# A change to a kernel

A Trainium2 kernel in Tile for eight cores. Each change is traced through the code before it is run; then its result is given, and at the end why.

## The inputs

From the reference program:

~~~python
D_MODEL = 1024
BATCH = 1
SEQ = 1024
DEPTH = 2
DEC_BATCH = 1
DEC_SEQ = 512
PAST_LEN = 128
GRID_W = 64
Q_BLOCK = 128
EPS = 1e-6
ROPE_THETA = 10000.0
NEG_INF = -1e30
A_HEADS = 8
A_HEAD_DIM = 64
DILATED_CONFIGS = ((128, 1), (512, 4), (2048, 16))
MLA_HEADS = 8
MLA_Q_RANK = 256
MLA_KV_RANK = 128
MLA_NOPE_DIM = 64
MLA_ROPE_DIM = 32
MLA_V_DIM = 64
C_HEADS = 16
C_KV_HEADS = 4
C_HEAD_DIM = 64
A_WIDTH = A_HEADS * A_HEAD_DIM
B_WIDTH = MLA_HEADS * MLA_V_DIM
AB_WIDTH = A_WIDTH + B_WIDTH
SPLIT_AB = list(np.cumsum([A_WIDTH, A_WIDTH, A_WIDTH, MLA_Q_RANK, MLA_KV_RANK, MLA_ROPE_DIM]))
IN_AB = 3 * A_WIDTH + MLA_Q_RANK + MLA_KV_RANK + MLA_ROPE_DIM + AB_WIDTH
C_WIDTH = C_HEADS * C_HEAD_DIM
C_KV_WIDTH = C_KV_HEADS * C_HEAD_DIM
SPLIT_C = list(np.cumsum([C_WIDTH, C_KV_WIDTH, C_KV_WIDTH]))
IN_C = C_WIDTH + 2 * C_KV_WIDTH + C_WIDTH
N_EVEN_LAYERS = (DEPTH + 1) // 2
N_ODD_LAYERS = DEPTH // 2
kernel_name = "hybrid_dilated_mla_axial_gqa_encoder"
def setup_float32(seed: int = 0) -> dict:
    key = jax.random.key(0)
    ks = jax.random.split(key, 16)
    def w(k, shape, fan_in):
        return jax.random.normal(k, shape, jnp.float32) * (fan_in ** -0.5)
    def gain(k, shape):
        return 1.0 + 0.05 * jax.random.normal(k, shape, jnp.float32)
    return {
        "x_prompt": jax.random.normal(ks[0], (BATCH, SEQ, D_MODEL), jnp.float32),
        "x_sample": jax.random.normal(ks[1], (DEC_BATCH, DEC_SEQ, D_MODEL), jnp.float32),
        "norm_pre": gain(ks[2], (DEPTH, D_MODEL)),
        "norm_post": gain(ks[3], (DEPTH, D_MODEL)),
        "w_in_ab": w(ks[4], (N_EVEN_LAYERS, D_MODEL, IN_AB), D_MODEL),
        "mla_q_norm": gain(ks[5], (N_EVEN_LAYERS, MLA_Q_RANK)),
        "w_uq": w(ks[6], (N_EVEN_LAYERS, MLA_Q_RANK, MLA_HEADS * (MLA_NOPE_DIM + MLA_ROPE_DIM)), MLA_Q_RANK),
        "mla_kv_norm": gain(ks[7], (N_EVEN_LAYERS, MLA_KV_RANK)),
        "w_ukv": w(ks[8], (N_EVEN_LAYERS, MLA_KV_RANK, MLA_HEADS * (MLA_NOPE_DIM + MLA_V_DIM)), MLA_KV_RANK),
        "w_out_ab": w(ks[9], (N_EVEN_LAYERS, AB_WIDTH, D_MODEL), AB_WIDTH),
        "w_in_c": w(ks[10], (N_ODD_LAYERS, D_MODEL, IN_C), D_MODEL),
        "c_q_norm": gain(ks[11], (N_ODD_LAYERS, C_HEAD_DIM)),
        "c_k_norm": gain(ks[12], (N_ODD_LAYERS, C_HEAD_DIM)),
        "w_out_c": w(ks[13], (N_ODD_LAYERS, C_WIDTH, D_MODEL), C_WIDTH),
    }
def setup_float32(seed=0):
    import zlib
    import numpy as np
    out = dict(_drawn_inputs(seed))
    spreads = {}
    factors = {'mla_q_norm': 3.33}
    for name, (base, spread) in spreads.items():
        noise = np.random.default_rng([zlib.crc32(name.encode()), seed]).standard_normal(out[name].shape)
        drawn = base * np.exp(spread * noise) if base else spread * noise
        out[name] = __import__('jax').numpy.asarray(drawn.astype(out[name].dtype))
    for name, factor in factors.items():
        out[name] = (out[name] * factor).astype(out[name].dtype)
    return out
def setup_inputs():
    return {k: jnp.asarray(v).astype(jnp.bfloat16) for k, v in setup_float32(0).items()}
~~~

## The kernel

This version passes the check below.

~~~python
import contextlib
import numpy as np
import concourse.bass as bass
import concourse.tile as tile
from concourse import mybir
F32, BF16, F16, I32 = mybir.dt.float32, mybir.dt.bfloat16, mybir.dt.float16, mybir.dt.int32
AF = mybir.ActivationFunctionType
ALU = mybir.AluOpType
AX = mybir.AxisListType
GROUPS = [list(range(8))]
EPS = 1e-6
SHARD = ("core_a", "core_b", "hbm")
TOK = ((0, 128), (128, 64))
WARM = 10
def input_shard_spec():
    return {
        "x_prompt": (None, SHARD, None),
        "x_sample": (None, SHARD, None),
    }
def _tables():
    fr = 10000.0 ** (-np.arange(16) / 16.0)
    rope = np.zeros((8, 128, 576), np.float32)
    dist = np.zeros((8, 128, 3, 1280), np.float16)
    p = np.arange(128)
    for c in range(8):
        for t, pos in enumerate((128 * c + p, 64 * c + p)):
            o = 192 * t
            ang = pos[:, None] * fr[None]
            cs, sn = np.cos(ang), np.sin(ang)
            rope[c, :, o + 0 : o + 32] = np.concatenate([cs, cs], 1)
            rope[c, :, o + 32 : o + 64] = np.concatenate([-sn, sn], 1)
            cc, ss = [], []
            for q in (pos // 64, pos % 64):
                a = q[:, None] * fr[None]
                cc += [np.cos(a), np.cos(a)]
                ss += [-np.sin(a), np.sin(a)]
            rope[c, :, o + 64 : o + 128] = np.concatenate(cc, 1)
            rope[c, :, o + 128 : o + 192] = np.concatenate(ss, 1)
        pos = np.concatenate([128 * c + p, 64 * c + p[:64]])
        ang = fr[:, None] * pos[None]
        cs, sn = np.cos(ang), np.sin(ang)
        rope[c, :, 384:576] = np.concatenate([np.ones((64, 192)), cs, cs, -sn, sn], 0)
        kp = 128 * np.arange(8)[None, :] + p[:, None]
        dp = kp[:, :, None] - (128 * c + np.arange(128))[None, None]
        ks = (64 * (p // 16) + p % 16)[:, None] + 16 * np.arange(4)[None]
        ds = ks[:, :, None] - (64 * c + np.arange(64))[None, None]
        d = np.abs(np.concatenate([dp.reshape(128, 1024), ds.reshape(128, 256)], 1))
        mult = (d <= 64).astype(int) + ((d % 4 == 0) & (d <= 256)) + (d % 16 == 0)
        dist[c, :, 0] = -d
        dist[c, :, 1] = mult
        dist[c, :, 2] = np.where(mult > 0, np.log(np.maximum(mult, 1)), -60000.0)
    return rope, dist
class Net:
    def __init__(self, tc, ins, outs, safe):
        self.tc, self.nc, self.ins, self.outs, self.safe = tc, tc.nc, ins, outs, safe
        self.n = 0
        self.par = 0
    def nm(self, s):
        self.n += 1
        return f"{'f' if self.safe else 'k'}{s}_{self.n}"
    def sb(self, shape, dt, tag, bufs=1):
        return self.pool.tile(shape, dt, name=self.nm(tag), tag=tag, bufs=bufs)
    def pb(self, shape=(128, 512), dt=F32):
        return self.psum.tile(list(shape), dt, name=self.nm("b"), tag="b", bufs=4)
    def ps(self):
        return self.psum.tile([128, 1024], F32, name=self.nm("s"), tag="s", bufs=2)
    def acopy(self, out, in_, scale=None):
        if scale is None:
            self.nc.scalar.copy(out, in_)
        else:
            self.nc.scalar.activation(out, in_, AF.Copy, scale=scale)
    def vcopy(self, out, in_, scale=None):
        if scale is None:
            self.nc.vector.tensor_copy(out, in_)
        else:
            self.nc.vector.tensor_scalar(out, in_, scale, None, op0=ALU.mult)
    def filler(self, n):
        z = self.ps()
        for i in range(2 * n):
            self.mm(z[:, 0:256], self.zlhs, self.zrhs)
    def mm(self, out, lhsT, rhs, start=True, stop=True):
        self.nc.tensor.matmul(out, lhsT=lhsT, rhs=rhs, start=start, stop=stop)
    def rstd(self, ms, n, eps=EPS):
        nc = self.nc
        rows = ms.shape[0]
        t = self.sb([rows, n], F32, f"rs_t{n}", 2)
        r = self.sb([rows, n], F32, f"rs_r{n}", 4)
        nc.vector.tensor_scalar(t[:], ms, eps, None, op0=ALU.add)
        nc.gpsimd.tensor_tensor(out=r[:], in0=t[:], in1=self.neghalf[:rows, :n], op=ALU.pow)
        return r
    def regroup(self, out, in_):
        self.nc.gpsimd.tensor_copy(
            out.rearrange("p j (r i) -> p j r i", r=8), in_.rearrange("p r (j i) -> p j r i", j=4)
        )
    @contextlib.contextmanager
    def exchange(self, outs, stream=None):
        with self.tc.collective(
            replica_groups=GROUPS, shared_outs=outs, sems=len(outs), stream=self.nm(stream) if stream else None
        ) as cc:
            i = iter(range(len(outs)))
            def send(out, in_, pattern="R p f -> S p R f"):
                k = next(i)
                inc = cc.remote_dma_broadcast_einops(out, in_, remote_sem=cc.sems[k], repeat=pattern)
                sent = cc.last_trigger
                cc.wait_inc(cc.sems[k], inc, acquire=[out])
                return sent
            yield send
    def after(self, dma, trigger):
        self.tc.add_manual_dep(
            dma.ins, trigger.ins.name,
            mybir.DependencyInfo(mybir.DependencyClass.Sync, mybir.DependencyReason.DATA), reason="send first",
        )
    def expo(self, S, groups, nk, nq, scale=1.0, bias=None):
        nc = self.nc
        P = self.sb([128, 1024], BF16, "P", 3 if self.safe else 4)
        if not self.safe:
            if bias is None:
                nc.scalar.activation(P[:], S[:], AF.Exp, scale=scale)
            else:
                h, o, w, zc = bias
                nc.scalar.activation(P[:], S[:], AF.Exp, scale=scale, accum_out=self.zraw[:, zc : zc + 1])
                pv = P[:].rearrange("p (g k) -> p g k", g=groups)
                nc.vector.tensor_tensor(out=pv, in0=pv, in1=self.E[:, h : h + groups, o : o + w], op=ALU.mult)
            return P
        sb = self.sb([128, 1024], F32, "safe_s", 1)
        nc.vector.tensor_scalar(sb[:], S[:], scale, None, op0=ALU.mult)
        if bias is not None:
            h, o, w, zc = bias
            for g in range(groups):
                b = self.sb([128, 1024], F32, "safe_b", 1)
                nc.vector.scalar_tensor_tensor(
                    b[:, :w], in0=self.dist[:, 0, o : o + w], scalar=float(2.0 ** -(h + g + 1)),
                    in1=self.dist[:, 2, o : o + w], op0=ALU.mult, op1=ALU.add,
                )
                v = sb[:, g * w : (g + 1) * w]
                nc.vector.tensor_tensor(out=v, in0=v, in1=b[:, :w], op=ALU.add)
        for g in range(groups):
            v = sb[:, g * nk * nq : (g + 1) * nk * nq].rearrange("p (k q) -> p k q", k=nk)
            mk = self.sb([128, nq], F32, "safe_mk", 1)
            nc.vector.tensor_reduce(mk[:], v.rearrange("p k q -> p q k"), axis=AX.X, op=ALU.max)
            mt = self.pb()
            nc.tensor.transpose(mt[:nq, :128], mk[:], self.ident32[:])
            m = self.sb([nq, 1], F32, "safe_m", 1)
            nc.vector.tensor_reduce(m[:], mt[:nq, :128], axis=AX.X, op=ALU.max)
            dg = self.sb([nq, nq], F32, "safe_dg", 1)
            nc.vector.tensor_scalar(dg[:], self.ident32[:nq, :nq], m[:, 0:1], None, op0=ALU.mult)
            mb = self.pb()
            nc.tensor.matmul(mb[:, :nq], lhsT=self.ones32[:nq, :], rhs=dg[:], start=True, stop=True)
            mbs = self.sb([128, nq], F32, "safe_mb", 1)
            nc.vector.tensor_copy(mbs[:], mb[:, :nq])
            nc.vector.tensor_tensor(
                out=v, in0=v, in1=mbs[:].unsqueeze(1).to_broadcast([128, nk, nq]), op=ALU.subtract
            )
        nc.scalar.activation(P[:], sb[:], AF.Exp)
        return P
    def normalize(self, o, z, out, zsave=None, gate=None):
        nc = self.nc
        rows, h = z.shape[0], z.shape[1]
        rz = self.sb([rows, h], F32, "rz", 4)
        nc.vector.reciprocal(rz[:], z)
        if gate is not None:
            nc.vector.tensor_scalar(rz[:], rz[:], gate[0], None, op0=ALU.mult)
        nc.vector.tensor_tensor(
            out=out, in0=o, in1=rz[:].unsqueeze(2).to_broadcast([rows, h, 64]), op=ALU.mult
        )
        if gate is not None:
            nc.vector.tensor_tensor(out=out, in0=out, in1=gate[1], op=ALU.mult)
        if zsave is not None:
            nc.vector.tensor_copy(zsave, z)
    def attend(self, units, hooks={}):
        wait = []
        for u, (score, ex, weighted) in enumerate(units):
            S = self.ps()
            score(S)
            P = self.expo(S, **ex)
            if u in hooks:
                hooks[u]()
            wait.append((weighted, P))
            if len(wait) > 2:
                f, p = wait.pop(0)
                f(p)
        for f, p in wait:
            f(p)
    def prompt_units(self, heads, kT, q, v, dst, scale, zs, bias=False, gate=None):
        st = {}
        def unit(i, h):
            def score(S):
                for R in range(8):
                    self.mm(S[:, R * 128 : R * 128 + 128], kT(h, R), q(h))
            def weighted(P):
                if i == 0:
                    st["o"] = self.pb((128, len(heads), 65))
                o = st["o"]
                for R in range(8):
                    self.mm(o[:, i, :], P[:, R * 128 : R * 128 + 128], v(h, R), R == 0, R == 7)
                if i == len(heads) - 1:
                    self.normalize(o[:, :, 0:64], o[:, :, 64], dst, zs, gate)
            ex = dict(groups=1, nk=8, nq=128, scale=scale, bias=(h, 0, 1024, h) if bias else None)
            return score, ex, weighted
        return [unit(i, h) for i, h in enumerate(heads)]
    def sample_unit(self, heads, kT, q, v, dst, scale, zs, bias=None, gate=None):
        def score(S):
            for i, h in enumerate(heads):
                for j in range(4):
                    self.mm(S[:, (i * 4 + j) * 64 : (i * 4 + j) * 64 + 64], kT(h, j), q(h))
        def weighted(P):
            o = self.pb((128, 4, 65))
            for i, h in enumerate(heads):
                for j in range(4):
                    self.mm(o[:64, i, :], P[:, (i * 4 + j) * 64 : (i * 4 + j) * 64 + 64], v(h, j), j == 0, j == 3)
            self.normalize(o[:64, :, 0:64], o[:64, :, 64], dst, zs, gate)
        ex = dict(groups=4, nk=4, nq=64, scale=scale, bias=bias and (heads[0], 1024, 256, bias))
        return score, ex, weighted
    def out_mm(self, yT, w, t, halves=(0, 1), wide=True, ks=range(8), ys=None, ends=(0, 7)):
        o, n = TOK[t]
        if ys is None:
            s = self.ps() if wide else None
            ys = [s[:, half * 512 : half * 512 + 512] if wide else self.pb()[:] for half in halves]
        for y, half in zip(ys, halves):
            for k in ks:
                self.mm(y[:n, :], yT[:, k, o : o + n], w[:, k, half * 512 : half * 512 + 512], k == ends[0], k == ends[1])
        return ys
    def out_norm(self, ys, gpost, xs, t, msx=None, wide=False):
        nc = self.nc
        n = TOK[t][1]
        ss = self.sb([n, 2], F32, f"oss{t}")
        tts = []
        def square(half):
            jk = self.sb([128, 512], BF16, "jk")
            nc.scalar.activation(
                jk[:n, :], ys[half][:n, :], AF.Square, scale=1024.0 ** -0.5, accum_out=ss[:, half : half + 1]
            )
        def gain(half):
            tt = self.sb([128, 512], BF16, "th", 2)
            nc.vector.tensor_tensor(
                out=tt[:n, :], in0=ys[half][:n, :], in1=gpost[:n, half * 512 : half * 512 + 512], op=ALU.mult
            )
            tts.append(tt)
        for f, half in ((square, 0), (square, 1), (gain, 0), (gain, 1)) if wide else ((square, 0), (gain, 0), (square, 1), (gain, 1)):
            f(half)
        ms = self.sb([n, 1], F32, f"oms{t}")
        nc.vector.scalar_tensor_tensor(ms[:], in0=ss[:, 0:1], scalar=EPS, in1=ss[:, 1:2], op0=ALU.add, op1=ALU.add)
        r = self.sb([n, 1], F32, f"orr{t}")
        nc.gpsimd.tensor_tensor(out=r[:], in0=ms[:], in1=self.neghalf[:n, 0:1], op=ALU.pow)
        def add():
            for half in range(2):
                cs = slice(half * 512, half * 512 + 512)
                nc.vector.scalar_tensor_tensor(
                    xs[t][:, cs], in0=tts[half][:n, :], scalar=r[:, 0:1], in1=xs[t][:, cs], op0=ALU.mult, op1=ALU.add
                )
        def squares():
            for half in range(2):
                jk = self.sb([128, 512], BF16, "jk")
                nc.scalar.activation(
                    jk[:n, :], xs[t][:, half * 512 : half * 512 + 512], AF.Square, scale=1024.0 ** -0.5,
                    accum_out=msx[:, half : half + 1],
                )
        return add, squares
    def run(self, tabs, flag_out=None):
        engines = {
            mybir.EngineType.PE, mybir.EngineType.Activation, mybir.EngineType.DVE, mybir.EngineType.Pool,
            mybir.EngineType.SP,
        }
        with self.tc.manual_schedule(engines=engines):
            self.body(tabs, flag_out)
    def body(self, tabs, flag_out):
        nc, tc, ins = self.nc, self.tc, self.ins
        rope_d, dist_d = tabs
        sb, mm = self.sb, self.mm
        wab, wc = ins["w_in_ab"][0], ins["w_in_c"][0]
        xs = [sb([128, 1024], BF16, "xp"), sb([64, 1024], BF16, "xs")]
        nc.sync.dma_start(out=xs[0][:], in_=ins["x_prompt"][0])
        nc.sync.dma_start(out=xs[1][:], in_=ins["x_sample"][0])
        def wslab(w, ap, c0, c1, after=None):
            d = nc.sync.dma_start(out=w, in_=ap.rearrange("(k p) c -> p k c", p=128)[:, :, c0:c1])
            if after is not None:
                self.after(d, after)
        def gload(eng, dst, src):
            eng.dma_start(out=dst, in_=src.rearrange("(k p) -> p k", p=128), allow_slow_non_contiguous=True)
        gcol = sb([128, 4, 8], BF16, "gcol")
        warm = sb([128, 1], F32, "warm")
        nc.vector.memset(warm[:], 0.0)
        nc.scalar.activation(warm[:], warm[:], AF.Exp)
        gload(nc.scalar, gcol[:, 0, :], ins["norm_pre"][0])
        w_lat = sb([128, 8, 416], BF16, "w8")
        wslab(w_lat[:], wab, 1536, 1952)
        wukv = sb([128, 8, 128], BF16, "wukv")
        nc.scalar.dma_start(out=wukv[:], in_=ins["w_ukv"][0].rearrange("p (h c) -> p h c", h=8))
        gload(nc.scalar, gcol[:, 2, 2:3], ins["mla_kv_norm"][0])
        gload(nc.scalar, gcol[:, 2, 0:2], ins["mla_q_norm"][0])
        pid = nc.sync.partition_id()
        rope = sb([128, 576], F32, "rope")
        nc.sync.dma_start(out=rope[:], in_=rope_d[bass.ds(pid, 1)].rearrange("c p f -> p (c f)"))
        self.dist = sb([128, 3, 1280], F16, "dist") if self.safe else sb([128, 2, 1280], F16, "gMk")
        nd = 3 if self.safe else 2
        nc.sync.dma_start(
            out=self.dist[:], in_=dist_d[bass.ds(pid, 1)].rearrange("c p t f -> p (c t) f")[:, 0:nd, :]
        )
        w_qkv = sb([128, 3, 8, 512], BF16, "w24")
        w_qa, w_ka, w_va = (w_qkv[:, i] for i in range(3))
        wslab(w_ka, wab, 512, 1024)
        wuq = sb([128, 2, 768], BF16, "wuq")
        nc.sync.dma_start(out=wuq[:], in_=ins["w_uq"][0].rearrange("(k p) c -> p k c", p=128))
        wslab(w_va, wab, 1024, 1536)
        self.neghalf = sb([128, 32], F32, "neghalf")
        nc.gpsimd.memset(self.neghalf[:], -0.5)
        self.ident32 = sb([128, 128], F32, "ident32" if self.safe else "latn0")
        nc.gpsimd.memset(self.ident32[:], 0.0)
        nc.gpsimd.affine_select(
            out=self.ident32[:], in_=self.ident32[:], compare_op=ALU.not_equal, fill=1.0, base=0,
            pattern=[[-1, 128]], channel_multiplier=1,
        )
        self.ident = ident = sb([128, 128], BF16, "ident")
        nc.gpsimd.tensor_copy(ident[:], self.ident32[:])
        krpad = sb([128, 2, 128], BF16, "krpad")
        nc.vector.memset(krpad[:], 0.0)
        qTp = sb([128, 8, 192], BF16, "qTp")
        nc.vector.memset(qTp[:], 0.0)
        self.ones = sb([128, 1], BF16, "ones")
        nc.vector.memset(self.ones[:], 1.0)
        if self.safe:
            self.ones32 = sb([128, 128], F32, "ones32")
            nc.vector.memset(self.ones32[:], 1.0)
        zall = sb([128, 2, 16], F32, "zall")
        nc.vector.memset(zall[:], 1.0)
        self.zraw = sb([128, 10], F32, "zraw")
        nc.vector.memset(self.zraw[:], 1.0)
        sendMk = sb([64, 8, 192], BF16, "sendM")
        sendMv = sb([128, 8, 65], BF16, "sendMv")
        sendR = sb([128, 192], BF16, "sendR")
        sendK = sb([128, 1288], BF16, "sendK")
        sendKv = sendK[:, 768:1288].rearrange("p (h c) -> p h c", h=8)
        sendVs = sb([64, 16, 65], BF16, "sendVs")
        for v in (sendMv[:], sendKv, sendVs[:]):
            nc.vector.memset(v[:, :, 64:65], 1.0)
        wgk = sb([128, 8, 128], BF16, "wgk")
        wg = sb([128, 8, 64], BF16, "wg")
        gM = sb([128, 16448], BF16, "gM")
        gMk = gM[:, 0:12288].rearrange("p (r h q) -> p r h q", r=8, h=8)
        gMv = gM[:, 12288:16448].rearrange("p (r h c) -> p r h c", r=8, h=8)
        gR = sb([128, 8, 192], BF16, "gR")
        gK = sb([128, 8, 1288], BF16, "gK")
        gVs = sb([128, 4, 1040], BF16, "gVs")
        zs = sb([128, 256], BF16, "junk")
        nc.gpsimd.memset(zs[:], 0.0)
        self.zlhs, self.zrhs = zs[:, 0:128], zs[:]
        self.filler(WARM)
        hT = sb([128, 8, 192], BF16, "hT")
        gc32 = sb([128, 4, 8], F32, "gc32")
        xn, rr = [], []
        for t, (o, n) in enumerate(TOK):
            ss = sb([n, 1], F32, f"hss{t}")
            h = sb([n, 1024], BF16, f"xn{t}")
            nc.scalar.activation(h[:], xs[t][:], AF.Square, scale=1024.0 ** -0.5, accum_out=ss[:])
            rr.append(self.rstd(ss[:], 1))
            xn.append(h)
        nc.gpsimd.memset(wgk[:, :, 64:128], 0.0)
        nc.scalar.copy(gc32[:, 2, 0:3], gcol[:, 2, 0:3])
        self.acopy(wgk[:, :, 0:64], wukv[:, :, 0:64], gc32[:, 2, 2:3])
        self.acopy(wg[:], wukv[:, :, 64:128], gc32[:, 2, 2:3])
        tps = []
        for t, (o, n) in enumerate(TOK):
            nc.vector.tensor_scalar(xn[t][:], xs[t][:], rr[t][:, 0:1], None, op0=ALU.mult)
            tp = self.pb((128, 8, 128), BF16)
            for k in range(8):
                nc.tensor.transpose(tp[:, k, :n], xn[t][:, k * 128 : (k + 1) * 128], ident[:n, :n])
            tps.append(tp)
        if not self.safe:
            self.E = sb([128, 8, 1280], BF16, "wE")
        def bias_exp(*hs):
            for h in hs:
                if not self.safe:
                    nc.scalar.activation(self.E[:, h, :], self.dist[:, 0, :], AF.Exp, scale=float(2.0 ** -(h + 1)))
        def bias_mult(*hs):
            for h in hs:
                if not self.safe:
                    nc.vector.tensor_tensor(out=self.E[:, h, :], in0=self.E[:, h, :], in1=self.dist[:, 1, :], op=ALU.mult)
        lps = []
        for t, (o, n) in enumerate(TOK):
            nc.vector.tensor_tensor(
                out=hT[:, :, o : o + n], in0=tps[t][:, :, :n], in1=gcol[:, 0, :].unsqueeze(2).to_broadcast([128, 8, n]),
                op=ALU.mult,
            )
            lp = self.pb()
            lps.append(lp)
            for k in range(8):
                mm(lp[:n, :416], hT[:, k, o : o + n], w_lat[:, k, 0:416], k == 0, k == 7)
        ckvT = sb([128, 192], BF16, "ckvT")
        cqT = sb([128, 2, 192], BF16, "cqT")
        def ka_pair(m, cp):
            kp = self.pb((128, 2, 192))
            for i in range(2):
                for k in range(8):
                    mm(kp[:, i, :], w_ka[:, k, (m + i) * 128 : (m + i + 1) * 128], hT[:, k, :], k == 0, k == 7)
            cp(sendK[:, m * 192 : (m + 2) * 192], kp[:].rearrange("p a b -> p (a b)"))
        rs = []
        for t, (o, n) in enumerate(TOK):
            lp = lps[t]
            ss = sb([n, 2], F32, f"lss{t}")
            jk = sb([128, 512], BF16, "jk")
            nc.scalar.activation(jk[:n, 0:128], lp[:n, 256:384], AF.Square, scale=128.0 ** -0.5, accum_out=ss[:, 1:2])
            nc.scalar.activation(jk[:n, 128:384], lp[:n, 0:256], AF.Square, scale=1.0 / 16.0, accum_out=ss[:, 0:1])
            rs.append(self.rstd(ss[:], 2))
            t1 = sb([n, 32], F32, f"kr1{t}")
            t2 = sb([n, 32], F32, f"kr2{t}")
            rp = rope[:n, 192 * t : 192 * t + 192]
            nc.vector.tensor_tensor(out=t1[:], in0=lp[:n, 384:416], in1=rp[:, 0:32], op=ALU.mult)
            nc.vector.tensor_tensor(out=t2[:, 0:16], in0=lp[:n, 400:416], in1=rp[:, 32:48], op=ALU.mult)
            nc.vector.tensor_tensor(out=t2[:, 16:32], in0=lp[:n, 384:400], in1=rp[:, 48:64], op=ALU.mult)
            nc.vector.tensor_tensor(
                out=krpad[:n, t, 64:128].rearrange("p (a b) -> p a b", a=2), in0=t1[:].unsqueeze(1).to_broadcast([n, 2, 32]),
                in1=t2[:].unsqueeze(1).to_broadcast([n, 2, 32]), op=ALU.add,
            )
        bias_exp(0)
        lns = []
        for t, (o, n) in enumerate(TOK):
            ln = sb([n, 384], BF16, f"latn{t}")
            nc.vector.tensor_scalar(ln[:, 256:384], lps[t][:n, 256:384], rs[t][:, 1:2], None, op0=ALU.mult)
            nc.scalar.activation(ln[:, 0:256], lps[t][:n, 0:256], AF.Copy, scale=rs[t][:, 0:1])
            lns.append(ln)
        wuqx = sb([128, 2, 8, 128], BF16, "wuqx")
        wuqh = wuq[:].rearrange("p k (h c) -> p k h c", h=8)
        def uq_columns(k):
            for d0, s0, n in ((0, 0, 96), (96, 80, 16), (112, 64, 16)):
                self.vcopy(wuqx[:, k, :, d0 : d0 + n], wuqh[:, k, :, s0 : s0 + n], gc32[:, 2, k : k + 1])
        uq_columns(0)
        ka_pair(0, self.acopy)
        for t, (o, n) in enumerate(TOK):
            ln = lns[t]
            tp = self.pb((128, 4, 128), BF16)
            nc.tensor.transpose(tp[:, 0, :n], ln[:, 256:384], ident[:n, :n])
            nc.tensor.transpose(tp[:, 1, :n], krpad[:n, t, :], ident[:n, :n])
            for k in range(2):
                nc.tensor.transpose(tp[:, 2 + k, :n], ln[:, k * 128 : (k + 1) * 128], ident[:n, :n])
            nc.vector.tensor_copy(ckvT[:, o : o + n], tp[:, 0, :n])
            nc.vector.tensor_copy(sendR[64:128, o : o + n], tp[64:128, 1, :n])
            nc.scalar.copy(cqT[:, :, o : o + n], tp[:, 2:4, :n])
        gMkf = gMk[0:64].rearrange("p r h q -> p r (h q)")
        gMvf = gMv.rearrange("p r h c -> p r (h c)")
        qmT = sb([128, 8, 192], BF16, "qmT")
        with self.exchange([gR[64:128], gMvf, gMkf, gK[:], gVs[:]]) as send:
            send(gR[64:128], sendR[64:128])
            for t, (o, n) in enumerate(TOK):
                vp = self.pb()
                mm(vp[:n, :], ckvT[:, o : o + n], wg[:].rearrange("p h c -> p (h c)"))
                dst = sendMv[:] if t == 0 else sendVs[:, 0:8]
                (self.acopy, self.vcopy)[t](dst[:, :, 0:64], vp[:n, :].rearrange("p (h c) -> p h c", h=8))
            sentV = send(gMvf, sendMv[:].rearrange("p h c -> p (h c)"))
            for m in range(0, 8, 2):
                kp = self.pb((128, 2, 192))
                for i in range(2):
                    mm(kp[:, i, :], wgk[:, m + i, :], ckvT[:])
                (self.acopy, self.vcopy)[m // 2 % 2](sendMk[:, m : m + 2, :], kp[0:64])
            sentK = send(gMkf, sendMk[:].rearrange("p h q -> p (h q)"))
            uq_columns(1)
            bias_exp(1, 2)
            for m in range(0, 8, 2):
                qp = self.pb((128, 2, 192))
                for i in range(2):
                    for k in range(2):
                        mm(qp[:, i, :], wuqx[:, k, m + i, :], cqT[:, k, :], k == 0, k == 1)
                nc.vector.tensor_tensor(
                    out=qmT[:, m : m + 2, :], in0=qp[:], in1=rope[:, 384:576].unsqueeze(1).to_broadcast([128, 2, 192]),
                    op=ALU.mult,
                )
            ka_pair(2, self.acopy)
            bias_exp(3, 4)
            for t, (o, n) in enumerate(TOK):
                vp = self.pb()
                for k in range(8):
                    mm(vp[:n, :], hT[:, k, o : o + n], w_va[:, k, :], k == 0, k == 7)
                dst = sendKv if t == 0 else sendVs[:, 8:16]
                self.acopy(dst[:, :, 0:64], vp[:n, :].rearrange("p (h c) -> p h c", h=8))
            send(gK[:], sendK[:])
            send(
                gVs[:], sendVs[:].rearrange("p h c -> p (h c)").rearrange_multi_partition("(j p) f -> j p f", j=4),
                "R j p f -> S (R p) j f",
            )
        bias_exp(5, 6, 7)
        for R in range(8):
            nc.vector.tensor_copy(gMk[64:128, R], gR[64:128, R, :].unsqueeze(1).to_broadcast([64, 8, 192]))
        bias_mult(*range(8))
        wslab(w_qa, wab, 0, 512, sentV)
        w_gate = sb([128, 8, 1024], BF16, "w24")
        wslab(w_gate[:], wab, 1952, 2976, sentK)
        w_o0 = sb([128, 8, 1024], BF16, "w16")
        wslab(w_o0[:], ins["w_out_ab"][0], 0, 1024)
        w_kv1 = sb([128, 8, 512], BF16, "w8")
        wslab(w_kv1[:], wc, 1024, 1536)
        gpost = []
        for l in range(2):
            gpost.append(sb([128, 1024], BF16, f"gpost{l}"))
            nc.sync.dma_start(out=gpost[l][:], in_=ins["norm_post"][l].partition_broadcast(128))
        gload(nc.sync, gcol[:, 1, :], ins["norm_pre"][1])
        gqk = sb([128, 2, 64], BF16, "gqk")
        nc.sync.dma_start(out=gqk[:, 0, :], in_=ins["c_q_norm"][0].partition_broadcast(128))
        nc.sync.dma_start(out=gqk[:, 1, :], in_=ins["c_k_norm"][0].partition_broadcast(128))
        gMs = sb([128, 8, 4, 128], BF16, "gMk")
        gKk = sb([128, 4, 4, 128], BF16, "wuqx")
        for a in range(8):
            self.regroup(gMs[:, a], gMk[:, :, a, 128:192])
        for a in range(4):
            self.regroup(gKk[:, a], gK[:, :, a * 192 + 128 : a * 192 + 192])
        O = [sb([128, 1024], BF16, "xn0"), sb([64, 1024], BF16, "xn1")]
        yT = sb([128, 8, 192], BF16, "sendM")
        gT = sb([128, 8, 192], BF16, "gT")
        mla_scale = 96.0 ** -0.5
        def Oh(t, c0):
            return O[t][:, c0 : c0 + 256].rearrange("p (h c) -> p h c", h=4)
        def qa_pair(m):
            qp = self.pb((128, 2, 192))
            for i in range(2):
                for k in range(8):
                    mm(qp[:, i, :], w_qa[:, k, (m + i) * 128 : (m + i + 1) * 128], hT[:, k, :], k == 0, k == 7)
            v = qTp[:].rearrange("p (m two) q -> p m two q", two=2)
            self.vcopy(v[0:64, m : m + 2, 0, :], qp[0:64], scale=0.125)
            self.vcopy(v[64:128, m : m + 2, 1, :], qp[64:128], scale=0.125)
        def gate_pair(c):
            g = self.pb((128, 2, 192))
            for i in range(2):
                for k in range(8):
                    mm(g[:, i, :], w_gate[:, k, (c + i) * 128 : (c + i + 1) * 128], hT[:, k, :], k == 0, k == 7)
            th = sb([128, 2, 192], F32, "th", 2)[:]
            nc.scalar.activation(th, g[:], AF.Tanh, scale=0.5)
            nc.vector.scalar_tensor_tensor(gT[:, c : c + 2, :], in0=th, scalar=1.0, in1=g[:], op0=ALU.add, op1=ALU.mult)
        heads = [list(range(4 * hg, 4 * hg + 4)) for hg in range(2)]
        units = []
        for hg in range(2):
            units += self.prompt_units(
                heads[hg], lambda h, R: gMk[:, R, h, 0:128], lambda h: qmT[:, h, 0:128],
                lambda h, R: gMv[:, R, h, :], Oh(0, 512 + hg * 256), mla_scale, zall[:, 0, 4 * hg : 4 * hg + 4],
            )
        for hg in range(2):
            units.append(self.sample_unit(
                heads[hg], lambda h, j: gMs[:, h, j, :], lambda h: qmT[:, h, 128:192],
                lambda h, j: gVs[:, j, h * 65 : h * 65 + 65], Oh(1, 512 + hg * 256), mla_scale,
                zall[:64, 1, 4 * hg : 4 * hg + 4],
            ))
        late = []
        for hg in range(2):
            late.append(self.sample_unit(
                heads[hg], lambda h, j: gKk[:, h // 2, j, :], lambda h: qTp[:, h, 128:192],
                lambda h, j: gVs[:, j, 520 + h * 65 : 585 + h * 65], Oh(1, hg * 256), 1.0,
                zall[:64, 1, 8 + 4 * hg : 12 + 4 * hg], bias=8 + hg,
            ))
        for hg in range(2):
            units += self.prompt_units(
                heads[hg], lambda h, R: gK[:, R, (h // 2) * 192 : (h // 2) * 192 + 128], lambda h: qTp[:, h, 0:128],
                lambda h, R: gK[:, R, 768 + h * 65 : 833 + h * 65], Oh(0, hg * 256), 1.0,
                zall[:, 0, 8 + 4 * hg : 12 + 4 * hg], bias=True,
            )
            if hg == 0:
                units += late
        def gated(t, kk):
            o, n = TOK[t]
            tp = self.pb((128, 4, 128), BF16)
            for k in range(4):
                nc.tensor.transpose(tp[:, k, :n], O[t][:, (kk + k) * 128 : (kk + k + 1) * 128], ident[:n, :n])
            nc.vector.scalar_tensor_tensor(
                yT[:, kk : kk + 4, o : o + n], in0=tp[:, :, :n], scalar=0.5, in1=gT[:, kk : kk + 4, o : o + n],
                op0=ALU.mult, op1=ALU.mult,
            )
        hooks = {
            4: lambda: qa_pair(0), 6: lambda: qa_pair(2), 17: lambda: gate_pair(4),
            18: lambda: (gate_pair(6), gated(0, 4), gated(1, 4)), 19: lambda: (gate_pair(0), gate_pair(2), gated(1, 0)),
        }
        self.attend(units, hooks)
        w_qg = sb([128, 2, 8, 1024], BF16, "gM")
        w_q1, w_gate1 = w_qg[:, 0], w_qg[:, 1]
        wslab(w_q1, wc, 0, 1024)
        wslab(w_gate1, wc, 1536, 2560)
        w_o1 = sb([128, 8, 1024], BF16, "w16" if self.safe else "wE")
        wslab(w_o1[:], ins["w_out_c"][0], 0, 1024)
        x1 = xs
        hT1 = sb([128, 8, 192], BF16, "hT")
        rx, rh = {}, {}
        def transposed(t):
            o, n = TOK[t]
            for kk in range(0, 8, 4):
                tp = self.pb((128, 4, 128), BF16)
                for k in range(4):
                    nc.tensor.transpose(tp[:, k, :n], x1[t][:, (kk + k) * 128 : (kk + k + 1) * 128], ident[:n, :n])
                nc.vector.tensor_tensor(
                    out=hT1[:, kk : kk + 4, o : o + n], in0=tp[:, :, :n],
                    in1=gcol[:, 1, kk : kk + 4].unsqueeze(2).to_broadcast([128, 4, n]), op=ALU.mult,
                )
        def row_scale(t, msx):
            n = TOK[t][1]
            m = sb([n, 1], F32, f"mx{t}")
            nc.vector.scalar_tensor_tensor(m[:], in0=msx[:, 0:1], scalar=EPS, in1=msx[:, 1:2], op0=ALU.add, op1=ALU.add)
            r = sb([n, 1], F32, f"rx{t}")
            nc.gpsimd.tensor_tensor(out=r[:], in0=m[:], in1=self.neghalf[:n, 0:1], op=ALU.pow)
            h = sb([n, 1], F32, f"rh{t}")
            nc.vector.tensor_scalar(h[:], r[:], 0.5, None, op0=ALU.mult)
            rx[t], rh[t] = r, h
        def qk_rope(x, n, H, t, w, out):
            W = H * 64
            self.par = 1 - self.par
            xv = sb([128, 512], F16, ("wuq", "gR")[self.par])
            nc.scalar.activation(xv[:n, :W], x, AF.Copy, scale=rx[t][:, 0:1])
            sq = sb([128, 512], F16, "wgk")
            ms = sb([128, 8], F32, "qms", 2)
            nc.scalar.activation(sq[:n, :W], xv[:n, :W], AF.Square, scale=0.125)
            t1 = sb([128, 512], F16, ("wg", "qt1")[self.par])
            t2 = sb([128, 512], F16, "sendMv")
            nc.vector.tensor_tensor(
                out=t1[:n, :W].rearrange("p (h d) -> p h d", h=H), in0=xv[:n, :W].rearrange("p (h d) -> p h d", h=H),
                in1=AB[:n, t, w, 0, :].unsqueeze(1).to_broadcast([n, H, 64]), op=ALU.mult,
            )
            nc.vector.tensor_reduce(ms[:n, :H], sq[:n, :W].rearrange("p (h d) -> p h d", h=H), axis=AX.X, op=ALU.add)
            r = self.rstd(ms[:n, :H], H)
            xr = xv[:n, :W].rearrange("p (h a b j) -> p h a b j", h=H, a=2, b=2)
            tv = t2[:n, :W].rearrange("p (h a b j) -> p h a b j", h=H, a=2, b=2)
            bv = AB[:n, t, w, 1, :].rearrange("p (a b j) -> p a b j", a=2, b=2)
            for b in range(2):
                nc.vector.tensor_tensor(
                    out=tv[:, :, :, b, :], in0=xr[:, :, :, 1 - b, :],
                    in1=bv[:, :, b, :].unsqueeze(1).to_broadcast([n, H, 2, 16]), op=ALU.mult,
                )
            nc.vector.tensor_tensor(out=t1[:n, :W], in0=t1[:n, :W], in1=t2[:n, :W], op=ALU.add)
            def scaled():
                if H == 4:
                    ov, iv = out.rearrange("p (h d) -> p h d", h=H), t1[:n, :W].rearrange("p (h d) -> p h d", h=H)
                    rv = r[:n, :H].unsqueeze(2).to_broadcast([n, H, 64])
                else:
                    ov = out.rearrange("p (i two d) -> p two i d", two=2, i=4)
                    iv = t1[:n, :].rearrange("p (two i d) -> p two i d", two=2, i=4)
                    rv = r[:n, :].rearrange("p (two i) -> p two i", two=2).unsqueeze(3).to_broadcast([n, 2, 4, 64])
                nc.vector.tensor_tensor(out=ov, in0=iv, in1=rv, op=ALU.mult)
            return scaled
        AB = sb([128, 2, 2, 2, 64], F16, "wukv")
        for t in range(2):
            for w in range(2):
                g = gqk[:, w, :]
                ro = rope[:, 192 * t : 192 * t + 192]
                nc.gpsimd.tensor_tensor(out=AB[:, t, w, 0, :], in0=ro[:, 64:128], in1=g, op=ALU.mult)
                gs = g.rearrange("p (a b j) -> p a b j", a=2, b=2)
                sv = ro[:, 128:192].rearrange("p (a b j) -> p a b j", a=2, b=2)
                dv = AB[:, t, w, 1, :].rearrange("p (a b j) -> p a b j", a=2, b=2)
                for b in range(2):
                    nc.gpsimd.tensor_tensor(out=dv[:, :, b, :], in0=sv[:, :, b, :], in1=gs[:, :, 1 - b, :], op=ALU.mult)
        send1 = sb([128, 648], BF16, "sendK")
        send1s = sb([64, 4, 65], BF16, "sendVs")
        nc.gpsimd.memset(send1[:, 256:520], 1.0)
        nc.gpsimd.memset(send1s[:], 1.0)
        kvs = {}
        def kv_mm(t):
            o, n = TOK[t]
            kp = self.pb()
            for k in range(8):
                mm(kp[:n, :], hT1[:, k, o : o + n], w_kv1[:, k, :], k == 0, k == 7)
            kvs[t] = kp
        def kv_post(t):
            o, n = TOK[t]
            kp = kvs[t]
            dst = send1[:, 256:516].rearrange("p (h c) -> p h c", h=4) if t == 0 else send1s[:]
            kk = sb([n, 256], BF16, f"latn{t}")
            fin = qk_rope(kp[:n, 0:256], n, 4, t, 1, kk[:])
            self.acopy(dst[:, :, 0:64], kp[:n, 256:512].rearrange("p (h c) -> p h c", h=4), rx[t][:, 0:1])
            return kk, fin
        def k_send(t, kk, cp):
            o, n = TOK[t]
            tp = self.pb((128, 2, 128), BF16)
            for m in range(2):
                nc.tensor.transpose(tp[:, m, :n], kk[:, m * 128 : m * 128 + 128], ident[:n, :n])
            c = (0, 520)[t]
            return lambda: cp(send1[:, c : c + 2 * n].rearrange("p (m q) -> p m q", m=2), tp[:, :, :n])
        g1all = sb([128, 5184], BF16, "gK")
        g1 = g1all[:, 0:4160].rearrange("p (r c) -> p r c", r=8)
        g1sk = g1all[:, 4160:5184].rearrange("p (r c) -> p r c", r=8)
        g1s = sb([128, 4, 260], BF16, "gVs")
        qT1 = sb([128, 2, 2, 4, 192], BF16, "gMk")
        nc.gpsimd.memset(qT1[:], 0.0)
        qq = [sb([128, 1024], BF16, "xn0"), sb([64, 1024], BF16, "xn1")]
        sg = [sb([128, 1024], BF16, "qmT"), sb([64, 1024], BF16, "qTp")]
        qps = {}
        def q_mm(half, t):
            o, n = TOK[t]
            qp = self.pb()
            for k in range(8):
                mm(qp[:n, :], hT1[:, k, o : o + n], w_q1[:, k, half * 512 : half * 512 + 512], k == 0, k == 7)
            qps[half, t] = qp
        def q_post(half, t):
            n = TOK[t][1]
            return qk_rope(qps[half, t][:n, :], n, 8, t, 0, qq[t][:, half * 512 : half * 512 + 512])
        def q_turn(half, t):
            o, n = TOK[t]
            tp = self.pb((128, 4, 128), BF16)
            qv = qq[t][:].rearrange("p (m i e) -> p m i e", m=2, i=4)
            for i in range(4):
                nc.tensor.transpose(tp[:, i, :n], qv[:, half, i, :], ident[:n, :n])
            self.acopy(qT1[0:64, half, 0, :, o : o + n], tp[0:64, :, :n])
            self.vcopy(qT1[64:128, half, 1, :, o : o + n], tp[64:128, :, :n])
        def gate1(t, half):
            o, n = TOK[t]
            cs = slice(half * 512, half * 512 + 512)
            g = self.pb()
            for k in range(8):
                mm(g[:n, :], hT1[:, k, o : o + n], w_gate1[:, k, cs], k == 0, k == 7)
            th = sb([128, 512], F32, "wuqx")
            nc.scalar.activation(th[:n, :], g[:n, :], AF.Tanh, scale=rh[t][:, 0:1])
            nc.vector.scalar_tensor_tensor(sg[t][:, cs], in0=th[:n, :], scalar=1.0, in1=g[:n, :], op0=ALU.add, op1=ALU.mult)
        msx = [sb([n, 2], F32, f"msx{t}") for t, (o, n) in enumerate(TOK)]
        ys = {}
        ys[0] = self.out_mm(yT, w_o0, 0, (0, 1), False, range(4, 8), None, (4, 3))
        def layer0_ok():
            a = sb([128, 32], F32, "oka")
            b = sb([128, 10], F32, "okb")
            mn = sb([128, 2], F32, "okm")
            zf = zall[:].rearrange("p a b -> p (a b)")
            nc.vector.tensor_scalar(a[:], zf, 1e-6, None, op0=ALU.is_ge)
            nc.vector.scalar_tensor_tensor(a[:], in0=zf, scalar=1e30, in1=a[:], op0=ALU.is_le, op1=ALU.mult)
            nc.vector.tensor_scalar(b[:], self.zraw[:], 1e24, None, op0=ALU.is_le)
            nc.vector.tensor_reduce(mn[:, 0:1], a[:], axis=AX.X, op=ALU.min)
            nc.vector.tensor_reduce(mn[:, 1:2], b[:], axis=AX.X, op=ALU.min)
            nc.vector.tensor_tensor(out=send1[:, 516:517], in0=mn[:, 0:1], in1=mn[:, 1:2], op=ALU.mult)
        layer0_ok()
        gated(0, 0)
        self.out_mm(yT, w_o0, 0, (0, 1), False, range(4), ys[0], (4, 3))
        add0, squares0 = self.out_norm(ys[0], gpost[0], xs, 0, msx[0])
        ys[1] = self.out_mm(yT, w_o0, 1)
        add0()
        squares0()
        transposed(0)
        row_scale(0, msx[0])
        add1, squares1 = self.out_norm(ys[1], gpost[0], xs, 1, msx[1], True)
        kv_mm(0)
        k0, fin0 = kv_post(0)
        q_mm(0, 0)
        fin0()
        kc = k_send(0, k0, self.acopy)
        add1()
        f00 = q_post(0, 0)
        kc()
        squares1()
        with self.exchange([g1]) as send:
            send(g1, send1[:, 0:520])
        gate1(0, 0)
        transposed(1)
        row_scale(1, msx[1])
        kv_mm(1)
        f00()
        q_turn(0, 0)
        k1, fin1 = kv_post(1)
        g1k = sb([128, 2, 4, 128], BF16, "gT")
        fq = {}
        def sample_k():
            k_send(1, k1, self.vcopy)()
            with self.exchange([g1sk, g1s[:]], "s") as send:
                send(g1sk, send1[:, 520:648])
                send(
                    g1s[:], send1s[:].rearrange("p h c -> p (h c)").rearrange_multi_partition("(j p) f -> j p f", j=4),
                    "R j p f -> S (R p) j f",
                )
        def q_norm(half, t):
            fq[half, t] = q_post(half, t)
        def g1k_regroup():
            for a in range(2):
                self.regroup(g1k[:, a], g1sk[:, :, a * 64 : a * 64 + 64])
        O1 = [sb([128, 1024], BF16, "rope"), sb([64, 1024], BF16, "xn1")]
        yT1 = sb([128, 8, 192], BF16, "sendM")
        gout = sb([128, 2, 8, 1024], BF16, "gM")
        gop, gos = gout[:, 0], gout[0:64, 1]
        def Og(x, t, g):
            return x[t][:, g * 256 : g * 256 + 256].rearrange("p (h c) -> p h c", h=4)
        def p_units(g):
            return self.prompt_units(
                list(range(4)), lambda i, R: g1[:, R, (g // 2) * 128 : (g // 2) * 128 + 128],
                lambda i: qT1[:, g // 2, g % 2, i, 0:128], lambda i, R: g1[:, R, 256 + g * 65 : 321 + g * 65],
                Og(O1, 0, g), 0.125, None, gate=(rh[0][:, 0:1], Og(sg, 0, g)),
            )
        def s_unit(g):
            return self.sample_unit(
                list(range(4)), lambda i, j: g1k[:, g // 2, j, :], lambda i: qT1[:, g // 2, g % 2, i, 128:192],
                lambda i, j: g1s[:, j, g * 65 : g * 65 + 65],
                Og(O1, 1, g), 0.125, None, gate=(rh[1][:, 0:1], Og(sg, 1, g)),
            )
        def turn(t, kk, n_k, cp):
            o, n = TOK[t]
            tp = self.pb((128, 4, 128), BF16)
            for k in range(n_k):
                nc.tensor.transpose(tp[:, k, :n], O1[t][:, (kk + k) * 128 : (kk + k + 1) * 128], ident[:n, :n])
            cp(yT1[:, kk : kk + n_k, o : o + n], tp[:, :n_k, :n])
        x2 = x1
        def sample_norm():
            fq["s"] = self.out_norm(ys[1], gpost[1], x2, 1)[0]
        def sample_out():
            fq["s"]()
            with self.exchange([gos], "e") as send:
                send(gos, x2[1][:])
            nc.sync.dma_start(out=self.outs[1][0].rearrange("(r p) d -> p r d", r=8), in_=gos)
        def sample_mm(half):
            ys[1] = (ys[1] if half else []) + self.out_mm(yT1, w_o1, 1, (half,), False)
        def prompt_mm(ks, first=False):
            ys[0] = self.out_mm(yT1, w_o1, 0, (0, 1), False, ks, None if first else ys[0])
        units = p_units(0) + p_units(1) + [s_unit(g) for g in range(4)] + p_units(2) + p_units(3)
        hooks = {
            0: lambda: (q_mm(0, 1), fin1()), 1: lambda: (sample_k(), q_norm(0, 1)), 2: lambda: q_mm(1, 1),
            3: lambda: (fq[0, 1](), q_norm(1, 1)), 4: lambda: (q_turn(0, 1), gate1(1, 0)),
            5: lambda: (fq[1, 1](), g1k_regroup()), 6: lambda: (q_turn(1, 1), q_mm(1, 0)), 7: lambda: q_norm(1, 0),
            8: lambda: gate1(1, 1), 9: lambda: fq[1, 0](), 10: lambda: q_turn(1, 0), 11: lambda: gate1(0, 1),
            12: lambda: turn(0, 0, 4, self.vcopy),
            13: lambda: turn(1, 0, 4, self.vcopy), 14: lambda: turn(1, 4, 4, self.vcopy),
            15: lambda: sample_mm(0), 16: lambda: sample_mm(1), 17: lambda: sample_norm(), 18: lambda: sample_out(),
            19: lambda: prompt_mm(range(4), True),
        }
        self.attend(units, hooks)
        turn(0, 4, 2, self.vcopy)
        prompt_mm(range(4, 6))
        turn(0, 6, 2, self.vcopy)
        if flag_out is not None:
            okc = sb([128, 1], BF16, "okc")
            nc.vector.tensor_reduce(okc[:], g1[:, :, 516], axis=AX.X, op=ALU.min)
            mx = sb([1, 2], F32, "mx")
            for w in range(2):
                nc.vector.tensor_reduce(mx[:, w : w + 1], gqk[0:1, w, :], axis=AX.X, op=ALU.max, apply_absolute_value=True)
            pr = sb([1, 1], F32, "pr")
            nc.vector.tensor_tensor(out=pr[:], in0=mx[:, 0:1], in1=mx[:, 1:2], op=ALU.mult)
            ok1 = sb([1, 1], F32, "ok1")
            nc.vector.tensor_scalar(ok1[:], pr[:], 8.0, 60.0, op0=ALU.mult, op1=ALU.is_le)
        prompt_mm(range(6, 8))
        self.out_norm(ys[0], gpost[1], x2, 0)[0]()
        with self.exchange([gop], "f") as send:
            send(gop, x2[0][:])
        nc.sync.dma_start(out=self.outs[0][0].rearrange("(r p) d -> p r d", r=8), in_=gop)
        if flag_out is not None:
            cnt = self.pb()
            mm(cnt[0:1, 0:1], okc[:], self.ones[:])
            ok2 = sb([1, 1], F32, "ok2")
            nc.vector.scalar_tensor_tensor(ok2[:], in0=cnt[0:1, 0:1], scalar=127.5, in1=ok1[:], op0=ALU.is_ge, op1=ALU.mult)
            nc.vector.tensor_scalar(flag_out, ok2[:], 0.5, None, op0=ALU.is_lt)
def kernel(tc, ins, outs):
    nc = tc.nc
    rope, dist = _tables()
    tabs = (nc.inline_tensor(rope, name="rope_tab"), nc.inline_tensor(dist, name="dist_tab"))
    with tc.sbuf_pool(name="flagp", bufs=1) as fp:
        flag = fp.tile([1, 1], I32, name="flag")
        net = Net(tc, ins, outs, False)
        with tc.sbuf_pool(name="sb", bufs=1) as net.pool, tc.psum_pool(name="ps", bufs=1) as net.psum:
            net.run(tabs, flag[:])
        rv = nc.values_load(flag[0:1, 0:1], min_val=0, max_val=1)
        with tc.If(rv != 0):
            net = Net(tc, ins, outs, True)
            with tc.sbuf_pool(name="sb2", bufs=1) as net.pool, tc.psum_pool(name="ps2", bufs=1) as net.psum:
                net.run(tabs)
~~~

## The check

Each version is built for the chip and then run in the instruction-level simulator with its race detector on. The run must end, and the outputs must be finite and agree with the reference within bounds. A version can fail by a data race, a semaphore race, a deadlock, NaN or inf, wrong values, a read of memory that it has not written, or a refusal by the build. The simulator fills memory that was never written with NaN and refuses most reads of bytes that still belong to an earlier tile. Tile gives a tile its slot at its first write; tiles of one tag take their slots in the order in which the code first writes them, while other ready work may be reordered; a deadlock over slots is found when the kernel is built.

## Change 1, to the kernel above

~~~diff
--- before.py
+++ after.py
@@ -3,6 +3,7 @@
 import concourse.bass as bass
 import concourse.tile as tile
 from concourse import mybir
+from concourse.libnrt import PhysicalAddress, get_dma_mask_from_physical, logical_to_physical_core_id
 F32, BF16, F16, I32 = mybir.dt.float32, mybir.dt.bfloat16, mybir.dt.float16, mybir.dt.int32
 AF = mybir.ActivationFunctionType
 ALU = mybir.AluOpType
@@ -105,6 +106,26 @@
                 cc.wait_inc(cc.sems[k], inc, acquire=[out])
                 return sent
             yield send
+    def gather(self, out, in_, stream):
+        def route(arm, rank):
+            at = arm.logical - arm.logical % 8
+            src, dst = (logical_to_physical_core_id(at + k, arm.node_id_4) for k in (rank, 0))
+            return PhysicalAddress.from_phys(dst, node_id=arm.node_id_4), get_dma_mask_from_physical(src, dst)
+        with self.tc.collective(
+            replica_groups=GROUPS, shared_outs=[out], sems=1, stream=self.nm(stream)
+        ) as cc:
+            for arm in self.tc.SwitchCoreId([mybir.EngineType.Pool]):
+                rank = arm.logical % 8
+                if rank == 0:
+                    cc.wait_entry_barrier(synchronizes=[out])
+                    total = sum(route(arm, k)[1].bit_count() for k in range(1, 8))
+                    cc.wait_inc(cc.sems[0], total, acquire=[out])
+                else:
+                    pa, mask = route(arm, rank)
+                    cc.remote_dma(
+                        out[:, rank - 1], in_, remote_sem=cc.sems[0], pid=pa.pnc, routing_id=pa.rid,
+                        dma_engine_mask=mask,
+                    )
     def after(self, dma, trigger):
         self.tc.add_manual_dep(
             dma.ins, trigger.ins.name,
@@ -760,7 +781,7 @@
         O1 = [sb([128, 1024], BF16, "rope"), sb([64, 1024], BF16, "xn1")]
         yT1 = sb([128, 8, 192], BF16, "sendM")
         gout = sb([128, 2, 8, 1024], BF16, "gM")
-        gop, gos = gout[:, 0], gout[0:64, 1]
+        gop, gos = gout[:, 0, 0:7], gout[0:64, 1, 0:7]
         def Og(x, t, g):
             return x[t][:, g * 256 : g * 256 + 256].rearrange("p (h c) -> p h c", h=4)
         def p_units(g):
@@ -786,9 +807,10 @@
             fq["s"] = self.out_norm(ys[1], gpost[1], x2, 1)[0]
         def sample_out():
             fq["s"]()
-            with self.exchange([gos], "e") as send:
-                send(gos, x2[1][:])
-            nc.sync.dma_start(out=self.outs[1][0].rearrange("(r p) d -> p r d", r=8), in_=gos)
+            self.gather(gos, x2[1][:], "e")
+            out = self.outs[1][0].rearrange("(r p) d -> p r d", r=8)
+            nc.sync.dma_start(out=out[:, 0], in_=x2[1][:])
+            nc.sync.dma_start(out=out[:, 1:8], in_=gos)
         def sample_mm(half):
             ys[1] = (ys[1] if half else []) + self.out_mm(yT1, w_o1, 1, (half,), False)
         def prompt_mm(ks, first=False):
@@ -799,7 +821,7 @@
             3: lambda: (fq[0, 1](), q_norm(1, 1)), 4: lambda: (q_turn(0, 1), gate1(1, 0)),
             5: lambda: (fq[1, 1](), g1k_regroup()), 6: lambda: (q_turn(1, 1), q_mm(1, 0)), 7: lambda: q_norm(1, 0),
             8: lambda: gate1(1, 1), 9: lambda: fq[1, 0](), 10: lambda: q_turn(1, 0), 11: lambda: gate1(0, 1),
-            12: lambda: turn(0, 0, 4, self.vcopy),
+            12: lambda: (turn(0, 0, 4, self.vcopy), nc.gpsimd.memset(gos, 0.0), nc.gpsimd.memset(gop, 0.0)),
             13: lambda: turn(1, 0, 4, self.vcopy), 14: lambda: turn(1, 4, 4, self.vcopy),
             15: lambda: sample_mm(0), 16: lambda: sample_mm(1), 17: lambda: sample_norm(), 18: lambda: sample_out(),
             19: lambda: prompt_mm(range(4), True),
@@ -820,9 +842,10 @@
             nc.vector.tensor_scalar(ok1[:], pr[:], 8.0, 60.0, op0=ALU.mult, op1=ALU.is_le)
         prompt_mm(range(6, 8))
         self.out_norm(ys[0], gpost[1], x2, 0)[0]()
-        with self.exchange([gop], "f") as send:
-            send(gop, x2[0][:])
-        nc.sync.dma_start(out=self.outs[0][0].rearrange("(r p) d -> p r d", r=8), in_=gop)
+        self.gather(gop, x2[0][:], "f")
+        out = self.outs[0][0].rearrange("(r p) d -> p r d", r=8)
+        nc.sync.dma_start(out=out[:, 0], in_=x2[0][:])
+        nc.sync.dma_start(out=out[:, 1:8], in_=gop)
         if flag_out is not None:
             cnt = self.pb()
             mm(cnt[0:1, 0:1], okc[:], self.ones[:])
~~~

### Trace

1. Hunks in order.
 - Import: `PhysicalAddress`, `get_dma_mask_from_physical`, `logical_to_physical_core_id`.
 - New `gather`: one collective, one semaphore, a `SwitchCoreId` on Pool. Rank 0 waits, and ranks 1 to 7 each send one `remote_dma`.
 - `gop, gos`: seven rank slots in place of eight, still inside `gout`, tag "gM".
 - `sample_out`: broadcast becomes `gather`, then two output DMAs (slot 0 from `x2[1]`, slots 1 to 7 from `gos`).
 - Hook 12: two Pool memsets, over `gos` and over `gop`.
 - Tail: the same replacement for `gop`, `x2[0]` and `self.outs[0]`.
 No PSUM bank changes.

2. Shapes. `gout` is [128, 2, 8, 1024], so `gos = gout[0:64, 1, 0:7]` is [64, 7, 1024] and `gop = gout[:, 0, 0:7]` is [128, 7, 1024]. A sender writes `out[:, rank - 1]`: rank 1 goes to slot 0, rank 4 to slot 3, rank 7 to slot 6. Each slot is [64, 1024] or [128, 1024], equal to `x2[1][:]` or `x2[0][:]`. The output view `"(r p) d -> p r d"` with r=8 gives [64, 8, 1024] for the sample, since 8 × 64 = 512 rows. `out[:, 1:8]` is [64, 7, 1024] and takes slot s into rank s+1. Rank 4's rows therefore sit in slot 3 and land in output block 4. The prompt works alike with p=128. Indices agree and nothing runs out of bounds.

3. Does rank 0's own block get written? `nc.sync.dma_start(out=out[:, 0], in_=x2[1][:])` supplies it. It comes after `fq["s"]()`, whose Vector instructions write `xs[1]`, a tracked dependency. In the tail, `out_norm(...)[0]()` precedes the same form for `x2[0]`. The two output DMAs touch disjoint rows, so they need no order between them.

4. Slot of "gM". The earlier tile is `w_qg`, holding `w_q1` and `w_gate1`. Its readers are `q_mm`, last at hook 6 with `q_mm(1, 0)`, and `gate1`, last at hook 11 with `gate1(0, 1)`. The first write of `gout` used to be the exchange at hook 18; it is now the memset at hook 12. Is any reader of `w_qg` written after that? Hooks 13 to 19 call `turn`, `sample_mm`, `sample_norm`, `sample_out` and `prompt_mm`, which read `w_o1`, not `w_qg`. The release is reachable.

5. Could Pool's wait for that slot form a cycle? Pool waits for the TensorE matmuls of `gate1(0, 1)`. Those need `hT1`, `w_gate1` and a `pb` slot, whose releases come from Vector or Scalar readers. The Pool work those paths use, such as `rstd` in `q_post`, was issued at hook 7 or earlier. The next Pool work after the memsets is the `pow` of `out_norm` at hook 17, later than everything the memsets wait for. No cycle is formed.

6. Legality and bytes. Pool memset on SBUF bf16 is legal; the Trainium skill bars GpSimd from PSUM, and this is SBUF. `gout` keeps its shape, so no space is added. Slot 7 of either half is neither written nor read.

7. Never-written reads on ranks 1 to 7. No peer writes there, yet `in_=gos` and `in_=gop` run on every core. Before those reads, `nc.gpsimd.memset(gos, 0.0)` and the `gop` memset cover all seven slots, in the fast path and in the safe one, since both run `body`. NaN and stale bytes are ruled out on every core.

8. Can a peer's data land on rank 0 before the memset, or while `w_qg` is still read? The collective names `shared_outs=[out]`, the declaration by which `exchange` protected the same tile, and `out` now has a local writer at hook 12 to order against. Rank 0 calls `cc.wait_entry_barrier(synchronizes=[out])`. Senders call only `cc.remote_dma`, with no barrier line. The old sending path also printed no barrier line around `remote_dma_broadcast_einops`, so an implicit wait in the send would explain why only the non-sending rank names it. That body is not printed; this is the riskiest ordering point, and no printed line shows a race.

9. Semaphore count. `total` sums `route(arm, k)[1].bit_count()` over k = 1 to 7, and each sender uses the mask from the same `route` with the same source and destination 0. The Trainium skill says each participating DMA engine posts its own +1 after its data and that only the full count means everything has landed. If every mask had 16 bits the wait would be 112; with other masks it follows them. Would an uneven mask break the count? `total` sums each sender's own bits, so it follows an uneven mask too. The masks themselves are not printed. A single wait for the full sum tolerates any arrival order of the seven.

10. Two gathers, two collectives: `self.nm("e")` and `self.nm("f")` give separate streams, each with its own semaphore, so increments of one do not meet the other's wait. Rank 0's Pool blocks in "e" until seven sends arrive. No sender waits for rank 0 beyond readiness, which rank 0 can signal after hook 12. No hang follows.

11. Rank 0's read of `gos` after arrival: `acquire=[out]` inside the arm marks the bytes, and the sync DMA reads `out` afterwards. The arms belong to one switch on Pool, so the read depends on that Pool work. On the senders, `x2` is only read after the send, by the output DMA, and two reads do not conflict.

12. Values on ranks 1 to 7. There `out[:, 0]` receives that rank's own rows and blocks 1 to 7 receive zeros. Rank 4 thus holds a wrong tensor, where previously all ranks held the full one. Is that compared? `input_shard_spec` covers inputs only, and the printed check does not say which core's output is taken. The memsets that keep the other ranks finite fit a result read from rank 0 alone. If all copies are compared, the version fails with wrong values; this remains the largest open risk.

13. Weighing. On rank 0 indices, shapes, slot release, count and initialisation all hold. The riskiest new access is the remote write into rank 0's `gout`, covered by `shared_outs=[out]` and the entry barrier, and read after `cc.wait_inc(cc.sems[0], total, acquire=[out])`. Wrong values from unfilled ranks come second to a pass, with an ordering race on the sends behind that. The forecast is a pass, held with moderate confidence.

Verdict before the run: it passes the check (chance of passing: 66 in 100).

### Result

The version passed the check.

## Why change 1 passed

A near version read memory that it had not written, or went out of bounds:

~~~text
concourse.bass_interp.WorkerFailure: Worker process crashed during simulation: 2 (exit code 1), 3 (exit code 1), 4 (exit code 1), 6 (exit code 1), 7 (exit code 1), 8 (exit code 1)
Worker 2 raised RuntimeError: Attempt to read data for sbuf tensor kgM_246_1380 (id: 180) accessed memory that's potentially conflicting with
- kgM_162_1111 (line 63, id: 110)
(The other workers' errors are in this exception's `ra
~~~

From that version to this one:

~~~diff
--- before.py
+++ after.py
@@ -822,5 +822,5 @@
             5: lambda: (fq[1, 1](), g1k_regroup()), 6: lambda: (q_turn(1, 1), q_mm(1, 0)), 7: lambda: q_norm(1, 0),
             8: lambda: gate1(1, 1), 9: lambda: fq[1, 0](), 10: lambda: q_turn(1, 0), 11: lambda: gate1(0, 1),
-            12: lambda: turn(0, 0, 4, self.vcopy),
+            12: lambda: (turn(0, 0, 4, self.vcopy), nc.gpsimd.memset(gos, 0.0), nc.gpsimd.memset(gop, 0.0)),
             13: lambda: turn(1, 0, 4, self.vcopy), 14: lambda: turn(1, 4, 4, self.vcopy),
             15: lambda: sample_mm(0), 16: lambda: sample_mm(1), 17: lambda: sample_norm(), 18: lambda: sample_out(),
~~~

The change could most easily have broken on the cores other than rank 0. In `gather` only rank 0 receives: each sender targets rank 0's `out[:, rank - 1]`. Yet every core runs `nc.sync.dma_start(out=out[:, 1:8], in_=gos)` and later the same with `gop`. On a sender, nothing in the exchange writes those seven slots locally.

Before the change, the broadcast in `exchange` filled `gos` and `gop` on every core, which made these reads good.

Now `nc.gpsimd.memset(gos, 0.0), nc.gpsimd.memset(gop, 0.0)` at hook 12 does it. It is `gout`'s first write, so it takes the "gM" slot. It comes after `gate1(0, 1)` at hook 11, the last reader of `w_qg`, and covers all seven slots of `gos` and of `gop`.

The near version differs only by those two memsets. Worker 2 then read `kgM_246_1380` in bytes still conflicting with `kgM_162_1111`. `nm` builds a name from the tag and a running number; the fast path has three "gM" tiles, and the first, `gM`, is number 26, so 246 is `gout` and 162 is `w_qg`. `gout` is read only by the two output DMAs, that of `gos` first in the code; the message does not print which one it was.

The rule, that bytes still belonging to an earlier tile may not be read, is the check's, shown in the message. On rank 0, `acquire=[out]` makes the output DMA wait for the seven sends' declared total.

The trace in hindsight. The forecast was right. Step 7 decided it, with the slot release in steps 4 and 5.

Step 10 is false in "Rank 0's Pool blocks in "e" until seven sends arrive": `cc.wait_inc` here only declares the count and holds no engine. Rank 0's later accesses to `out` wait.

Step 11 is false in "so the read depends on that Pool work": the read waits on the count announced through `acquire=[out]`, even after the join.

Step 8 rested on an unprinted send body, step 9 on unprinted masks and step 12 on an unstated comparison. The simulator pass settles, for this checker, that the ordering and counts hold and that zeros in blocks 1 to 7 on the other ranks are accepted. The chip was not run.

To carry over. When a broadcast to all cores becomes a gather to one, check each later read of the receive buffer on the cores that no longer receive, and find the local write that fills it after the slot's earlier tile is done.
